# A change to a kernel

A Trainium2 kernel in Tile. Each change is traced through the code before it is run; then its result is given, and at the end why.

## The inputs

From the reference program:

~~~python
D_MODEL = 1024
BATCH = 1
SEQ = 1024
DEPTH = 2
DEC_BATCH = 8
DEC_SEQ = 4
PAST_LEN = 4096
PAGE_SIZE = 128
F32 = jnp.float32
HEAD_DIM = 64
ROT_DIM = HEAD_DIM // 4
ROPE_THETA = 500000.0
BLOCK = 128
A_Q_HEADS = 8
A_KV_HEADS = 2
A_GROUP = A_Q_HEADS // A_KV_HEADS
A_WINDOW = 128
B_DILATIONS = ((128, 1), (512, 4), (2048, 16))
N_B_GROUPS = 3
B_Q_HEADS = 8
B_KV_HEADS = 2
B_GROUP = B_Q_HEADS // B_KV_HEADS
A_QW = A_Q_HEADS * HEAD_DIM
A_KW = A_KV_HEADS * HEAD_DIM
B_QW = N_B_GROUPS * B_Q_HEADS * HEAD_DIM
B_KW = N_B_GROUPS * B_KV_HEADS * HEAD_DIM
MIX0 = A_QW + B_Q_HEADS * HEAD_DIM
IN0 = A_QW + 2 * A_KW + B_QW + 2 * B_KW + MIX0
C_HEADS = 4
C_HEAD_DIM = 256
MIX1 = C_HEADS * C_HEAD_DIM
IN1 = 5 * MIX1 + 2 * C_HEADS
CHUNK = 128
DN_ALPHA = (2 * DEPTH) ** 0.25
DN_BETA = (8 * DEPTH) ** -0.25
LN_EPS = 1e-5
MH_EPS = 1e-6
NEG_INF = -1e30
N_EVEN = (DEPTH + 1) // 2
N_ODD = DEPTH // 2
kernel_name = 'hybrid_swa_dilated_mlstm_deepnorm_step'
~~~

The reference program's inputs, by name, type and shape:

~~~text
x_prompt: float32 [1, 1024, 1024]
x_sample: float32 [8, 4, 1024]
cache_a_kv: float32 [1, 8, 128, 2, 2, 64]
cache_b0_kv: float32 [1, 8, 128, 2, 2, 64]
cache_b1_kv: float32 [1, 8, 512, 2, 2, 64]
cache_b2_kv: float32 [1, 8, 2048, 2, 2, 64]
state_c_mem: float32 [1, 8, 4, 256, 256]
state_c_norm: float32 [1, 8, 4, 256]
state_c_max: float32 [1, 8, 4]
w_in0: float32 [1, 1024, 4096]
sinks0: float32 [1, 8]
w_out0: float32 [1, 1024, 1024]
w_in1: float32 [1, 1024, 5128]
b_gates1: float32 [1, 8]
mh_norm1: float32 [1, 1024]
w_out1: float32 [1, 1024, 1024]
ln_g: float32 [2, 1024]
ln_b: float32 [2, 1024]
~~~

## The kernel

This version passes the check below. Parts that the changes do not touch are left out, as marked.

~~~python
import numpy as np
import concourse.bass as bass
from concourse import mybir
F32 = mybir.dt.float32
F32R = mybir.dt.float32r
AF = mybir.ActivationFunctionType
OP = mybir.AluOpType
AX = mybir.AxisListType
PSUM = bass.MemoryType.PSUM
DRAM = bass.MemoryType.DRAM
TP, TS, T = 1024, 32, 1056
CH = ((0, 384), (384, 384), (768, 288))
DIL = (1, 1, 4, 16)
ROWS = (128, 128, 512, 2048)
CACHES = ('cache_a_kv', 'cache_b0_kv', 'cache_b1_kv', 'cache_b2_kv')
ALPHA = 4 ** 0.25
LN_EPS, MH_EPS = 1e-5, 1e-6
# ... lines 18 to 23 stand in the diff
    def load(self, out, in_):
        return self.nc.sync.dma_start(out, in_)
    def hi(self, out, in_, scale=1.0):
        return self.nc.scalar.activation(out, in_, AF.Copy, scale=scale)
    def lo(self, out, in_, hi, scale=1.0):
        if scale == 1.0:
            return self.nc.vector.tensor_tensor(out, in_, f(hi), OP.subtract)
        return self.nc.vector.scalar_tensor_tensor(out, in_, scale, f(hi), op0=OP.mult, op1=OP.subtract)
    def wtile(self, src):
        raw = self.wraw.tile([128, 1024], F32, tag="wraw", name="wr")
        self.load(raw, src.rearrange("p k c -> p (k c)"))
        wh = self.wsp.tile([128, 8, 128], F32R, tag="wh", name="wh")
        wl = self.wsp.tile([128, 8, 128], F32R, tag="wl", name="wl")
# ... lines 37 to 46 stand in the diff
                nc.tensor.matmul(ps[:, :n], wh[:, k, :], xh[:, k, :n], start=k == 0, stop=False)
# ... lines 48 to 57 stand in the diff
        t2 = self.tmp.tile([128, 384], F32, tag="rt2", name="rt2")
        cs = self.tmp.tile([128, 2, 384], F32, tag="rcs", name="rcs")
        self.load(cs[:, :, :n], self.A['rope'][:, :, t0:t0 + n])
        nc.vector.tensor_tensor(t1[:, :n], ps, cs[:, 0, :n], OP.mult)
        nc.vector.tensor_tensor(t2[0:64, :n], ps[64:128], cs[64:128, 1, :n], OP.mult)
        nc.vector.tensor_tensor(t2[64:128, :n], ps[0:64], cs[0:64, 1, :n], OP.mult)
        nc.vector.tensor_tensor(dst, t1[:, :n], t2[:, :n], OP.add)
    def proj_q(self, g):
        nc = self.nc
        dil = DIL[g]
        QH, QL, QS = self.QH[g], self.QL[g], self.QS[g]
        for j in range(4):
            sh = self.stage.tile([128, T], F32R, tag="sh", name="sh")
            sl = self.stage.tile([128, T], F32R, tag="sl", name="sl")
            qs = self.stage.tile([128, TS], F32, tag="qs", name="qs")
            def evac(c, t0, n, ps):
                src = ps
                if j == 3:
                    rr = self.tmp.tile([128, 384], F32, tag="rr", name="rr")
                    self.rope(rr[:, :n], ps, t0, n)
                    src = rr[:, :n]
                if c == 2:
                    nc.scalar.activation(qs, src[:, 256:288], AF.Copy, scale=0.125)
                    n = 256
                a, b = t0 // dil, (t0 + n) // dil
                def pv(ap):
                    if dil == 1:
                        return ap[:, t0:t0 + n]
                    return ap[:, :TP].rearrange("p (r n) -> p n r", r=dil)[:, a:b, :]
                s = src[:, :n]
                if dil > 1:
# ... lines 89 to 95 stand in the diff
            self.load(QS[r0:r0 + 128, :], qs)
    def proj_kv(self):
        nc, A, O = self.nc, self.A, self.O
# ... lines 99 to 111 stand in the diff
                self.lo(sl[:, :TP], KF[:, j, :TP], sh[:, :TP])
                r0 = 128 * ((j + 1) % 4)
# ... lines 114 to 136 stand in the diff
                for j in range(4):
                    sl_ = 128 * ((j + 1) % 4)
                    nc.tensor.transpose(tk[:m, sl_:sl_ + 128], KF[:, j, 128 * i:128 * i + m], self.ident)
                nc.scalar.activation(KV[:m, 0, :].rearrange("p (h d) -> p d h", h=8),
                                     tk[:m].rearrange("p (d h) -> p d h", h=8), AF.Copy)
                if i < 8:
                    vh = kt.tile([128, 512], F32R, tag="vh", name="vh")
                    vl = kt.tile([128, 512], F32R, tag="vl", name="vl")
# ... lines 145 to 160 left out
        Q1 = self.qp.tile([128, 4, 512], F32R, tag="Q1", name="Q1")
# ... lines 162 to 167 left out
        Q2 = self.qp.tile([65, 4, 512], F32R, tag="Q2", name="Q2")
# ... lines 169 to 176 left out
        src = self.KH.rearrange("(d h) t -> h d t", h=8)[2 * g + kv]
        K1 = self.kp.tile([128, TP], F32R, tag="K1", name="K1")
# ... lines 179 to 190 left out
        src = self.KL.rearrange("(d h) t -> h d t", h=8)[2 * g + kv]
        K2 = self.kp.tile([65, TP], F32R, tag="K2", name="K2")
# ... lines 193 to 221 left out
    def blocks(self, g, qb):
        prev = (g in (0, 1) and qb > 0) or (g == 2 and qb % 2 == 1)
        return ([(qb - 1, 1)] if prev else []) + [(qb, 0)]
    def stats(self, g, kv, hf, Q1, K1, ST):
# ... lines 226 to 235 stand in the diff
                    h = 2 * hp + u
                    q0 = 128 * (qb % 4)
                    nc.tensor.matmul(st[:, u, :], Q1[:, h, q0:q0 + 128], K1[:, w0:w0 + 256], start=True, stop=True)
# ... lines 239 to 246 stand in the diff
        nc.tensor.transpose(tr[:32, :128], ST, self.ident)
        NM = self.sm.tile([32, 128], F32R, tag="NM", name="NM")
        nc.scalar.activation(NM, tr[:32, :128], AF.Copy, scale=-1.0)
        self.load(dst.rearrange("h (b q) -> (h b) q", q=128), f(NM))
    def scores(self, g, kv, hf, Q1, Q2, K1, K2, V, emit):
        nc = self.nc
        for qb in range(4 * hf, 4 * hf + 4):
            q0 = 128 * (qb % 4)
            bl = self.blocks(g, qb)
            av = self.pp.tile([66, 512], F32, tag="av", name="av")
            for bi, (kb, kind) in enumerate(bl):
                sc = self.pp.tile([128, 512], F32, tag="sc", name="sc")
# ... lines 259 to 277 left out
                self.hi(ph, p)
                self.lo(pl, p, ph)
                first, last = bi == 0, bi == len(bl) - 1
                nc.tensor.matmul(av, V[0][:, kb, :], ph, start=first, stop=False)
# ... lines 282 to 287 stand in the diff
        if g == 2:
            r, hf = qb // 2, qb % 2
            return OD.rearrange("p h (n r) -> p h n r", r=4)[:, :, 128 * hf:128 * hf + 128, r]
        return OD.rearrange("p h (n r) -> p h r n", r=16)[:, :, 2 * qb:2 * qb + 2, :]
# ... lines 292 to 295 left out
    def finish(self, OD, ty, kv, sink_nm=None):
# ... lines 297 to 310 left out
    def attn_a(self, kv):
        nc = self.nc
        K1, K2, V = self.k1_load(0, kv), self.k2_load(0, kv), self.v_load(0, kv)
        ST = self.sm.tile([128, 32], F32, tag="ST", name="ST")
# ... lines 315 to 321 stand in the diff
        OD = self.odp.tile([65, 4, TP], F32, tag="OD", name="OD")
        def emit(qb, av):
# ... lines 324 to 337 stand in the diff
        nrt = self.odp.tile([4, 3, TP], F32R, tag="OD", name="nr")
        nr = [nrt[:, i, :] for i in range(3)]
        for i in range(3):
            self.load(f(nr[i]), self.NMB[kv][i])
        c = nr[0]
        for i, dil in ((1, 4), (2, 16)):
            v = nr[i].rearrange("p (r n) -> p n r", r=dil)
            cv = c.rearrange("p (n r) -> p n r", r=dil)
            nc.vector.tensor_tensor(cv, f(cv), f(v), OP.min)
        for i, dil in ((1, 4), (2, 16)):
            v = nr[i].rearrange("p (r n) -> p n r", r=dil)
            cv = c.rearrange("p (n r) -> p n r", r=dil)
            nc.vector.tensor_copy(v, f(cv))
        for i in range(3):
            self.load(self.CM[kv][i], f(nr[i]))
    def attn_b(self, kv):
        nc = self.nc
        OD = self.odp.tile([65, 4, TP], F32, tag="OD", name="OD")
        for gi, g in enumerate((1, 2, 3)):
            K1, K2, V = self.k1_load(g, kv), self.k2_load(g, kv), self.v_load(g, kv)
            def emit(qb, av, g=g):
                o = self.od_view(OD, g, qb)
                a = self.av_view(av[0:65], g)
                if g == 1:
                    nc.vector.tensor_copy(o, a)
                elif g == 2:
                    nc.vector.tensor_tensor(o, a, o, OP.add)
                else:
                    for s in range(2):
                        nc.vector.tensor_tensor(o[:, :, s, :], a[:, :, s, :], o[:, :, s, :], OP.add)
# ... lines 368 to 374 stand in the diff
        sz = self.stage.tile([128, T], F32, tag="sh", name="sz")
        def evac(c, t0, n, ps):
# ... lines 377 to 383 stand in the diff
        QS = sp.tile([128, 8, 32], F32, tag="QS", name="QS")
        nc.gpsimd.memset(QS, 0.0)
        KS = sp.tile([128, 32], F32, tag="KS", name="KS")
        for kv in range(2):
# ... lines 388 to 391 left out
        sT = self.pp.tile([128, 512], F32, tag="sc", name="sT")
        so = sT[:, 0:256].rearrange("p (h t) -> p h t", h=8)
        if g < 2:
            KT = st.tile([128, 8, 128], F32, tag="KT", name="KT")
# ... lines 396 to 400 left out
                KT = st.tile([128, 2, 4, 128], F32, tag="KT", name="KT")
# ... lines 402 to 410 left out
        tr = self.pp.tile([128, 2, 256], F32, tag="tr", name="trs")
# ... lines 412 to 415 left out
        mk = self.masks[:, 0 if g < 2 else 1, :]
# ... lines 417 to 426 left out
        nc, A = self.nc, self.A
        for c in range(2):
            nc.vector.tensor_scalar(sM[:, c, :], sM[:, c, :], rec[:, c:c + 1], None, op0=OP.mult)
        pT = self.pp.tile([128, 512], F32, tag="sc", name="pT")
# ... lines 431 to 441 left out
            VC = st.tile([128, 8, 128], F32, tag="KT", name="VC")
# ... lines 443 to 448 left out
                VC = st.tile([128, 2, 4, 128], F32, tag="KT", name="VC")
# ... lines 450 to 457 left out
        for kv in range(2):
# ... lines 459 to 461 left out
    def sample_attn(self):
        nc = self.nc
        with self.tc.tile_pool(name="smp", bufs=1) as sp, self.tc.tile_pool(name="smt", bufs=4) as st:
# ... lines 465 to 504 left out
        st = self.sm2.tile([128, 2, 6], F32, tag="lst", name="lst")
# ... lines 506 to 528 left out
        kv, h4 = h // 4, h % 4
# ... lines 530 to 540 left out
        for c, (t0, n) in enumerate(CH):
            self.hi(M[c][0][:, j, :n], z[:, t0:t0 + n], 0.5)
            self.lo(M[c][1][:, j, :n], z[:, t0:t0 + n], M[c][0][:, j, :n], 0.5)
    def load_wo(self, src, wp):
        wh, wl = [], []
        for k in range(8):
            raw = self.wraw.tile([128, 1024], F32, tag="wraw", name="wr")
            self.load(raw, src[:, k, :])
            h = wp.tile([128, 1024], F32R, tag=f"oh{k}", name="oh")
            l = wp.tile([128, 1024], F32R, tag=f"ol{k}", name="ol")
            self.hi(h, raw)
            self.lo(l, raw, h)
            wh.append(h)
            wl.append(l)
        return wh, wl
# ... lines 556 to 571 stand in the diff
                        nc.tensor.matmul(ps[:m], ml[:, k, off:off + m], wh[k][:, ns], start=False, stop=False)
                        nc.tensor.matmul(ps[:m], mh[:, k, off:off + m], wl[k][:, ns], start=False, stop=k == 7)
                    nc.vector.scalar_tensor_tensor(r[:m, ns], xr[:m, ns], ALPHA, ps[:m], op0=OP.mult, op1=OP.add)
                y = xr
                self.layer_norm(m, i, r, lnp[:, 0, :], lnp[:, 1, :], y, lp)
                consume(i, m, y)
    def layer0(self):
        nc, tc, A, O = self.nc, self.tc, self.A, self.O
# ... lines 580 to 591 left out
        self.FD = [[dt(f"FD{t}{i}", [4, TP]) for i in range(2)] for t in range(2)]
        self.SZ = [dt(f"SZ{j}", [128, T]) for j in range(8)]
        self.X1 = dt("X1", [T, 1024])
        self.VS = self.cst.tile([32, 512], F32, name="VSs")
# ... lines 596 to 641 stand in the diff
                tags = (("x2", self.x2p), ("0", self.xp), ("1", self.xp))
                self.XT1 = []
                def consume(i, m, y):
                    self.load(self.X1[128 * i:128 * i + m], y[:m])
                    c, off = i // 3, 128 * (i % 3)
                    if i % 3 == 0:
                        tg, pool = tags[c]
                        self.XT1.append(tuple(pool.tile([128, 8, CH[c][1]], F32R, tag=f"x{u}{tg}", name=f"x1{u}{c}")
# ... lines 650 to 656 stand in the diff
                        ks = slice(4 * hf, 4 * hf + 4)
                        self.hi(xh[:, ks, off:off + m], tr[:, :, :m])
                        self.lo(xl[:, ks, off:off + m], tr[:, :, :m], xh[:, ks, off:off + m])
                self.out_proj(M, W, A['xtok'], lnp, consume)
    def gates(self):
        nc, tc, A, O = self.nc, self.tc, self.A, self.O
        dp = self.dram
        GR = self.GR = dp.tile([2, 4, T], F32, name="GR")
        DCd = dp.tile([4, 16], F32, name="DCd")
        with tc.tile_pool(name="gt", bufs=1) as gp:
# ... lines 667 to 680 left out
                ps = self.pp.tile([128, 512], F32, tag="pj", name="pg")
# ... lines 682 to 729 left out
            tr = self.pp.tile([128, 512], F32, tag="tr", name="trg")
# ... lines 731 to 743 left out
    def token_tail(self, h, i, m, num, so, em, mixf, SZ, t0):
# ... lines 745 to 751 left out
        t = self.ms.tile([128, 256], F32, tag="ht", name="ht")
        nc.vector.scalar_tensor_tensor(t[:m], so[:m], 1.0, num[:m, 0:256], op0=OP.add, op1=OP.mult)
        st = self.ms.tile([128, 6], F32, tag="hst", name="hst")
# ... lines 755 to 758 left out
        nc.vector.tensor_scalar(mv[:m, 1:2], mv[:m, 1:2], c, c, op0=OP.mult, op1=OP.mult)
        rs, nb = self.rstd(m, mv, MH_EPS, "h")
        nc.vector.tensor_scalar(w[:m, 2:3], rs[:m], c, None, op0=OP.mult)
        nc.scalar.activation(t[:m], t[:m], AF.Identity, scale=w[:m, 2:3], bias=nb[:m])
# ... lines 763 to 803 stand in the diff
            self.load(raw, A['w1vo'][h][:, k:k + 2, :].rearrange("p k c -> p (k c)"))
            vh = self.vo.tile([128, 2, 512], F32R, tag="voh", name="voh")
            vl = self.vo.tile([128, 2, 512], F32R, tag="vol", name="vol")
# ... lines 807 to 815 stand in the diff
            xh, xl = self.XT1[c]
            ps = self.pp.tile([128, 512], F32, tag="pj", name="pvo")
            for k in range(8):
                vh, vl = wv[k // 2][0][:, k % 2, :], wv[k // 2][1][:, k % 2, :]
                nc.tensor.matmul(ps[:m], xh[:, k, off:off + m], vh, start=k == 0, stop=False)
                nc.tensor.matmul(ps[:m], xl[:, k, off:off + m], vh, start=False, stop=False)
                nc.tensor.matmul(ps[:m], xh[:, k, off:off + m], vl, start=False, stop=k == 7)
            V = self.ms.tile([128, 258], F32, tag="V", name="V")
            nc.gpsimd.memset(V[:, 256:258], 1.0)
# ... lines 825 to 835 stand in the diff
            kw = self.ms.tile([128, 256], F32, tag="kw", name="kw")
            nc.scalar.activation(kw[:m], tk[:m, 0:256], AF.Copy, scale=self.TM[:m, i, 4 + h:5 + h])
            num = self.pp.tile([128, 512], F32, tag="av", name="num")
            nc.tensor.matmul(num[:m, 0:257], SP[:m, :m], V[:m, 0:257], start=True, stop=i == 0)
# ... lines 840 to 846 stand in the diff
                    if i == 0:
                        nc.vector.tensor_copy(C[:, k, 0:257], U[:, 0:257])
                    else:
                        nc.vector.scalar_tensor_tensor(C[:, k, 0:257], C[:, k, 0:257], self.DC[:, h, i:i + 1],
                                                       U[:, 0:257], op0=OP.mult, op1=OP.add)
                if i == 7:
                    self.load(O['cmemp'][h].rearrange("(k p) v -> p k v", p=128), C[:, :, 0:256])
                    nc.vector.tensor_copy(self.NC[:, 64 + 2 * h:66 + 2 * h], C[:, :, 256])
            else:
                QP = self.ms.tile([128, 2, 9, 32], F32, tag="QP", name="QP", bufs=1)
# ... lines 857 to 885 stand in the diff
        with tc.tile_pool(name="l1c", bufs=1) as lc:
            self.TM = lc.tile([128, 9, 12], F32, name="TM")
            self.DC = lc.tile([128, 4, 16], F32, name="DC")
            self.NC = lc.tile([128, 72], F32, name="NC")
            self.mhg = lc.tile([128, 8], F32, name="mhg")
            self.load(self.mhg, A['mhg'])
            self.caus = lc.tile([128, 160], F32, name="caus")
            self.load(self.caus, A['caus'])
            self.seqm = lc.tile([32, 8], F32, name="seqm")
# ... lines 895 to 906 stand in the diff
            nc.vector.tensor_copy(NR, tr[:72, 0:128])
            self.load(O['cnorms'].rearrange("s h (k p) -> (s h k) p", p=128), NR[0:64])
            self.load(O['cnormp'].rearrange("h (k p) -> (h k) p", p=128), NR[64:72])
    def out1(self):
        nc, tc, A, O = self.nc, self.tc, self.A, self.O
# ... lines 912 to 914 left out
        with tc.tile_pool(name="wo1", bufs=1) as wp:
# ... lines 916 to 925 left out
            with tc.tile_pool(name="lnc1", bufs=1) as lc:
# ... lines 927 to 931 left out
    def shift_caches(self):
        for g in range(4):
            R = ROWS[g]
            for s in range(8):
                n = (R - 4) * 256 // 16
                src = self.A[CACHES[g]][s, 4:R].rearrange("r c -> (r c)").rearrange("(a n) -> a n", n=n)
                dst = self.O['kvs'][g][s, 0:R - 4].rearrange("r k c -> (r k c)").rearrange("(a n) -> a n", n=n)
                self.load(dst, src)
    def body(self):
        nc, tc = self.nc, self.tc
        with tc.tile_pool(name="dram", bufs=1, space=DRAM) as self.dram, \
                tc.tile_pool(name="cst", bufs=1) as self.cst, \
                tc.tile_pool(name="sm2", bufs=2) as self.sm2, \
                tc.tile_pool(name="wraw", bufs=2) as self.wraw, \
                tc.tile_pool(name="xp", bufs=1) as self.xp, \
                tc.tile_pool(name="psum", bufs=2, space=PSUM) as pp:
            class PP:
                nb = {"pj": 2, "sc": 2, "av": 1, "st": 2, "tr": 1}
                def tile(s, shape, dt, tag, name):
                    return pp.tile(shape, dt, tag=tag, name=name, bufs=s.nb[tag])
            self.pp = PP()
            self.ident = self.cst.tile([128, 128], F32, name="ident")
# ... lines 954 to 966 stand in the diff
    d = {}
    x = np.concatenate([a['x_prompt'][0], a['x_sample'].reshape(TS, 1024)], 0)
    d['xtok'] = c(x)
# ... lines 970 to 973 left out
    def heads(first):
# ... lines 975 to 994 left out
    for g, name in enumerate(CACHES):
        ca = a[name][0]
        R = ROWS[g]
# ... lines 998 to 1010 left out
    d['w1f'] = c(np.stack([tiles(o + 128 * j + np.arange(128)) for o in (0, 1024, 4096) for j in range(8)]))
# ... lines 1012 to 1035 left out
    rope = np.zeros((128, 2, T), np.float32)
    rope[:, 0] = np.repeat(np.concatenate([co, co]), 8, axis=0)
    rope[:, 1] = np.repeat(np.concatenate([si, -si]), 8, axis=0)
    d['rope'] = rope
# ... lines 1040 to 1048 stand in the diff
    nn = np.arange(32)[None]
    tt, ss = (tok % 4)[:, None], (tok // 4)[:, None]
    ma = np.concatenate([np.where(kk >= tt, 0, NEG), np.where((nn // 4 == ss) & (nn % 4 <= tt), 0, NEG)], 1)
    mb = np.concatenate([np.zeros((128, 128)), np.where(nn == tok[:, None], 0, NEG)], 1)
# ... lines 1053 to 1058 left out
def build(tc, a, o):
    A = dict(a)
    A['kt'] = [a[f'kt{g}'] for g in range(4)]
    A['vc'] = [a[f'vc{g}'] for g in range(4)]
    O = dict(o)
# ... lines 1064 to 1086 left out
~~~

## The check

Each version is built for the chip and then run in the instruction-level simulator with its race detector on. The run must end, and the outputs must be finite and agree with the reference within bounds. A version can fail by a data race, a semaphore race, a deadlock, NaN or inf, wrong values, a read of memory that it has not written, or a refusal by the build. The simulator fills memory that was never written with NaN and refuses most reads of bytes that still belong to an earlier tile. Tile gives a tile its slot at its first write; tiles of one tag take their slots in the order in which the code first writes them, while other ready work may be reordered; a deadlock over slots is found when the kernel is built.

## Change 1, to the kernel above

~~~diff
--- before.py
+++ after.py
@@ -18,6 +18,21 @@
 NEG = -1e30
 def f(ap):
     return ap.bitcast(F32)
+def weave(*streams):
+    live = [[g, 0.0, tot] for g, tot in streams]
+    while live:
+        for x in sorted(live, key=lambda x: x[1] / x[2]):
+            try:
+                w = next(x[0])
+            except StopIteration:
+                live.remove(x)
+                break
+            if w is not None:
+                x[1] += w
+                break
+def run(g):
+    for _ in g:
+        pass
 class Builder:
     def __init__(self, tc, A, O):
         self.tc, self.nc, self.A, self.O = tc, tc.nc, A, O
@@ -37,10 +52,11 @@
         self.hi(wh.rearrange("p k c -> p (k c)"), raw)
         self.lo(wl.rearrange("p k c -> p (k c)"), raw, wh.rearrange("p k c -> p (k c)"))
         return wh, wl
-    def proj_feat(self, src, X, evac):
-        nc = self.nc
-        wh, wl = self.wtile(src)
-        for c, (t0, n) in enumerate(CH):
+    def proj_feat(self, src, X, evac, W=None, chunks=(0, 1, 2)):
+        nc = self.nc
+        wh, wl = W or self.wtile(src)
+        for c in chunks:
+            t0, n = CH[c]
             ps = self.pp.tile([128, 512], F32, tag="pj", name="pj")
             xh, xl = X[c]
             for k in range(8):
@@ -48,10 +64,7 @@
                 nc.tensor.matmul(ps[:, :n], wh[:, k, :], xl[:, k, :n], start=False, stop=False)
                 nc.tensor.matmul(ps[:, :n], wl[:, k, :], xh[:, k, :n], start=False, stop=k == 7)
             evac(c, t0, n, ps[:, :n])
-    def split_x(self, c, k, raw, X):
-        n = CH[c][1]
-        self.hi(X[c][0][:, k, :n], raw)
-        self.lo(X[c][1][:, k, :n], raw, X[c][0][:, k, :n])
+            yield n * 0.0102
     def rope(self, dst, ps, t0, n):
         nc = self.nc
         t1 = self.tmp.tile([128, 384], F32, tag="rt1", name="rt1")
@@ -89,7 +102,7 @@
                     s = s.rearrange("p (n r) -> p n r", r=dil)
                 self.hi(pv(sh), s, 0.125)
                 self.lo(pv(sl), s, pv(sh), 0.125)
-            self.proj_feat(self.A['w0f'][4 + 4 * g + j], self.X0, evac)
+            yield from self.proj_feat(self.A['w0f'][4 + 4 * g + j], self.X0, evac)
             r0 = 128 * ((j + 1) % 4)
             self.load(QH[r0:r0 + 128, :], f(sh[:, :TP]))
             self.load(QL[r0:r0 + 128, :], f(sl[:, :TP]))
@@ -99,13 +112,34 @@
         tc = self.tc
         with tc.tile_pool(name="kvp", bufs=1) as kp, tc.tile_pool(name="kvt", bufs=2) as kt:
             KF = kp.tile([128, 4, T], F32, name="KF")
+            xraw = lambda: kp.tile([128, 2, 384], F32, tag="xraw", name="xraw", bufs=4)
+            W = []
+            def load_w(j):
+                raw = kp.tile([128, 1024], F32, tag="kwr", name="kwr", bufs=2)
+                self.load(raw, A['w0f'][j].rearrange("p k c -> p (k c)"))
+                wh = kp.tile([128, 8, 128], F32R, tag="kwh", name="kwh", bufs=4)
+                wl = kp.tile([128, 8, 128], F32R, tag="kwl", name="kwl", bufs=4)
+                self.hi(wh.rearrange("p k c -> p (k c)"), raw)
+                self.lo(wl.rearrange("p k c -> p (k c)"), raw, wh.rearrange("p k c -> p (k c)"))
+                W.append((wh, wl))
+            for c, (t0, n) in enumerate(CH):
+                for k in range(0, 8, 2):
+                    if c == 0 and k == 2:
+                        load_w(0)
+                    raw = xraw()
+                    self.load(raw[:, :, :n], A['xT'][:, k:k + 2, t0:t0 + n])
+                    self.hi(self.X0[c][0][:, k:k + 2, :], raw[:, :, :n])
+                    self.lo(self.X0[c][1][:, k:k + 2, :], raw[:, :, :n], self.X0[c][0][:, k:k + 2, :])
+                for j in range(4):
+                    if c == 0 and j:
+                        load_w(j)
+                    def evac(c, t0, n, ps):
+                        if j == 3:
+                            self.rope(KF[:, 3, t0:t0 + n], ps, t0, n)
+                        else:
+                            nc.scalar.activation(KF[:, j, t0:t0 + n], ps, AF.Copy)
+                    run(self.proj_feat(None, self.X0, evac, W[j], (c,)))
             for j in range(4):
-                def evac(c, t0, n, ps):
-                    if j == 3:
-                        self.rope(KF[:, 3, t0:t0 + n], ps, t0, n)
-                    else:
-                        nc.scalar.activation(KF[:, j, t0:t0 + n], ps, AF.Copy)
-                self.proj_feat(A['w0f'][j], self.X0, evac)
                 sh = self.stage.tile([128, T], F32R, tag="sh", name="sh")
                 sl = self.stage.tile([128, T], F32R, tag="sl", name="sl")
                 self.hi(sh[:, :TP], KF[:, j, :TP])
@@ -114,23 +148,25 @@
                 self.load(self.KH[r0:r0 + 128, :], f(sh[:, :TP]))
                 self.load(self.KL[r0:r0 + 128, :], f(sl[:, :TP]))
                 self.load(self.KS[r0:r0 + 128, :], KF[:, j, TP:T])
-            wvh = kp.tile([128, 8, 512], F32R, name="wvh")
-            wvl = kp.tile([128, 8, 512], F32R, name="wvl")
+            wv = []
             for k in range(0, 8, 2):
-                raw = self.wraw.tile([128, 1024], F32, tag="wraw", name="wr")
+                raw = kp.tile([128, 1024], F32, tag="kwr", name="kwr", bufs=2)
                 self.load(raw, A['w0v'][:, k:k + 2, :].rearrange("p k c -> p (k c)"))
-                h = wvh[:, k:k + 2, :].rearrange("p k c -> p (k c)")
-                self.hi(h, raw)
-                self.lo(wvl[:, k:k + 2, :].rearrange("p k c -> p (k c)"), raw, h)
+                vh = kp.tile([128, 2, 512], F32R, tag="kwh", name="wvh", bufs=4)
+                vl = kp.tile([128, 2, 512], F32R, tag="kwl", name="wvl", bufs=4)
+                self.hi(vh.rearrange("p k c -> p (k c)"), raw)
+                self.lo(vl.rearrange("p k c -> p (k c)"), raw, vh.rearrange("p k c -> p (k c)"))
+                wv.append((vh, vl))
             for i in range(9):
                 m = 128 if i < 8 else 32
                 c, off = i // 3, 128 * (i % 3)
                 xh, xl = self.X0[c]
                 ps = self.pp.tile([128, 512], F32, tag="pj", name="pj")
                 for k in range(8):
-                    nc.tensor.matmul(ps[:m], xh[:, k, off:off + m], wvh[:, k, :], start=k == 0, stop=False)
-                    nc.tensor.matmul(ps[:m], xl[:, k, off:off + m], wvh[:, k, :], start=False, stop=False)
-                    nc.tensor.matmul(ps[:m], xh[:, k, off:off + m], wvl[:, k, :], start=False, stop=k == 7)
+                    vh, vl = wv[k // 2][0][:, k % 2, :], wv[k // 2][1][:, k % 2, :]
+                    nc.tensor.matmul(ps[:m], xh[:, k, off:off + m], vh, start=k == 0, stop=False)
+                    nc.tensor.matmul(ps[:m], xl[:, k, off:off + m], vh, start=False, stop=False)
+                    nc.tensor.matmul(ps[:m], xh[:, k, off:off + m], vl, start=False, stop=k == 7)
                 KV = kt.tile([128, 2, 512], F32, tag="KV", name="KV")
                 nc.scalar.activation(KV[:m, 1, :], ps[:m], AF.Copy)
                 tk = self.pp.tile([128, 512], F32, tag="tr", name="tk")
@@ -226,10 +262,10 @@
         nc = self.nc
         for qb in range(4 * hf, 4 * hf + 4):
             prev = len(self.blocks(g, qb)) > 1
-            if g == 3:
-                w0, mk = (128 * qb, 2) if qb % 2 == 0 else (128 * qb - 128, 3)
-            else:
-                w0, mk = (128 * qb - 128, 0) if prev else (128 * qb, 1)
+            own = 128 if prev or (g == 3 and qb % 2) else 0
+            w0 = 128 * qb - own
+            c0, n = (0, 256) if prev else (own, 128)
+            mk = self.maskq[:, 256:384] if g == 3 else self.maskq[:, 256 - n:256]
             for hp in range(2):
                 st = self.pp.tile([128, 2, 256], F32, tag="st", name="st")
                 for u in range(2):
@@ -239,8 +275,9 @@
                 for u in range(2):
                     h = 2 * hp + u
                     junk = self.sm.tile([128, 256], F32, tag="junk", name="junk")
-                    nc.vector.tensor_tensor_reduce(junk, st[:, u, :], self.maskq[:, mk, :], 1.0, -3e38,
+                    nc.vector.tensor_tensor_reduce(junk[:, :n], st[:, u, c0:c0 + n], mk, 1.0, -3e38,
                                                    OP.add, OP.max, ST[:, 8 * h + qb:8 * h + qb + 1])
+            yield 0.45
     def neg_rows(self, ST, dst):
         nc = self.nc
         tr = self.pp.tile([128, 512], F32, tag="tr", name="trm")
@@ -282,6 +319,7 @@
                 nc.tensor.matmul(av, V[1][:, kb, :], ph, start=False, stop=False)
                 nc.tensor.matmul(av, V[0][:, kb, :], pl, start=False, stop=last)
             emit(qb, av)
+            yield 1.1 * len(bl)
     def od_view(self, OD, g, qb):
         if g in (0, 1):
             return OD[:, :, 128 * qb:128 * qb + 128]
@@ -315,7 +353,7 @@
         Q1s = []
         for hf in range(2):
             Q1 = self.q1_load(0, kv, hf)
-            self.stats(0, kv, hf, Q1, K1, ST)
+            yield from self.stats(0, kv, hf, Q1, K1, ST)
             Q1s.append(Q1)
         nc.vector.tensor_tensor(ST, ST, self.sinkb[:, 32 * kv:32 * kv + 32], OP.max)
         self.neg_rows(ST, self.NMA[kv])
@@ -324,14 +362,14 @@
             nc.vector.tensor_copy(self.od_view(OD, 0, qb), self.av_view(av[0:65], 0))
         for hf in range(2):
             Q2 = self.q2_load(0, kv, hf, self.NMA[kv])
-            self.scores(0, kv, hf, Q1s[hf], Q2, K1, K2, V, emit)
+            yield from self.scores(0, kv, hf, Q1s[hf], Q2, K1, K2, V, emit)
         self.finish(OD, 0, kv, self.NMA[kv])
     def attn_b_stats(self, g, kv):
         K1 = self.k1_load(g, kv)
         ST = self.sm.tile([128, 32], F32, tag="ST", name="ST")
         for hf in range(2):
             Q1 = self.q1_load(g, kv, hf)
-            self.stats(g, kv, hf, Q1, K1, ST)
+            yield from self.stats(g, kv, hf, Q1, K1, ST)
         self.neg_rows(ST, self.NMB[kv][g - 1])
     def attn_b_max(self, kv):
         nc = self.nc
@@ -368,7 +406,7 @@
             for hf in range(2):
                 Q1 = self.q1_load(g, kv, hf)
                 Q2 = self.q2_load(g, kv, hf, self.CM[kv][g - 1])
-                self.scores(g, kv, hf, Q1, Q2, K1, K2, V, emit)
+                yield from self.scores(g, kv, hf, Q1, Q2, K1, K2, V, emit)
         self.finish(OD, 1, kv)
     def proj_z0(self, j):
         nc = self.nc
@@ -377,7 +415,7 @@
             th = self.tmp.tile([128, 384], F32, tag="rt1", name="th")
             nc.scalar.activation(th[:, :n], ps, AF.Tanh, scale=0.5)
             nc.vector.scalar_tensor_tensor(sz[:, t0:t0 + n], th[:, :n], 1.0, ps, op0=OP.add, op1=OP.mult)
-        self.proj_feat(self.A['w0f'][20 + j], self.X0, evac)
+        yield from self.proj_feat(self.A['w0f'][20 + j], self.X0, evac)
         self.load(self.SZ[j], sz)
     def sample_group(self, g, sp, st):
         nc, A = self.nc, self.A
@@ -556,16 +594,16 @@
     def out_proj(self, M, W, xres, lnp, consume):
         nc = self.nc
         wh, wl = W
-        with self.tc.tile_pool(name="lnp", bufs=2) as lp:
+        with self.tc.tile_pool(name="lnp", bufs=3) as lp:
             for i in range(9):
                 m = 128 if i < 8 else 32
                 c, off = i // 3, 128 * (i % 3)
                 mh, ml = M[c]
                 xr = lp.tile([128, 1024], F32, tag="xr", name="xr")
                 self.load(xr[:m], xres[128 * i:128 * i + m])
-                r = lp.tile([128, 1024], F32, tag="r", name="r")
+                r = xr
                 for n in range(2):
-                    ps = self.pp.tile([128, 512], F32, tag="pj", name="py")
+                    ps = self.pp.tile([128, 512], F32, tag=("pj", "sc")[n], name="py")
                     ns = slice(512 * n, 512 * n + 512)
                     for k in range(8):
                         nc.tensor.matmul(ps[:m], mh[:, k, off:off + m], wh[k][:, ns], start=k == 0, stop=False)
@@ -596,46 +634,54 @@
         self.OS = self.cst.tile([128, 8, 32], F32, name="OSs")
         self.X0 = [(self.xp.tile([128, 8, n], F32R, tag=f"xh{c}", name=f"xh{c}"),
                     self.xp.tile([128, 8, n], F32R, tag=f"xl{c}", name=f"xl{c}")) for c, (t0, n) in enumerate(CH)]
-        for c, (t0, n) in enumerate(CH):
-            for k in range(0, 8, 2):
-                raw = self.wraw.tile([128, 2, 384], F32, tag="wraw", name="xr")
-                self.load(raw[:, :, :n], A['xT'][:, k:k + 2, t0:t0 + n])
-                self.hi(self.X0[c][0][:, k:k + 2, :], raw[:, :, :n])
-                self.lo(self.X0[c][1][:, k:k + 2, :], raw[:, :, :n], self.X0[c][0][:, k:k + 2, :])
-        with tc.tile_pool(name="stage", bufs=1) as self.stage, tc.tile_pool(name="tmp", bufs=1) as self.tmp:
+        with tc.tile_pool(name="stage", bufs=1, side="right") as self.stage, \
+                tc.tile_pool(name="tmp", bufs=1, side="right") as self.tmp:
             self.proj_kv()
             with tc.tile_pool(name="qp", bufs=2) as self.qp, tc.tile_pool(name="kp", bufs=2) as self.kp, \
                     tc.tile_pool(name="vp", bufs=2) as self.vp, tc.tile_pool(name="ppool", bufs=2) as self.ppool, \
                     tc.tile_pool(name="odp", bufs=1) as self.odp, tc.tile_pool(name="sm", bufs=1) as self.sm:
-                self.maskq = self.sm.tile([128, 4, 256], F32, name="maskq")
+                self.maskq = self.sm.tile([128, 384], F32, name="maskq")
                 self.load(self.maskq, A['maskq'])
                 self.sinkb = self.sm.tile([128, 64], F32, name="sinkb")
                 self.load(self.sinkb, A['sinkb'])
                 self.sinkc = self.sm.tile([32, 2], F32, name="sinkc")
                 self.load(self.sinkc, A['sinkc'])
-                self.proj_q(0)
-                self.attn_a(0)
-                self.attn_a(1)
-                for g in (1, 2, 3):
-                    self.proj_q(g)
-                for kv in range(2):
+                run(self.proj_q(0))
+                self.done = 0
+                def projections():
                     for g in (1, 2, 3):
-                        self.attn_b_stats(g, kv)
-                    self.attn_b_max(kv)
-                for kv in range(2):
-                    self.attn_b(kv)
-                for j in (0, 1, 2, 3, 4, 5, 6, 7):
-                    self.proj_z0(j)
-        self.sample_attn()
+                        yield from self.proj_q(g)
+                        self.done = g
+                def attention():
+                    for kv in range(2):
+                        yield from self.attn_a(kv)
+                    for g in (1, 2):
+                        while self.done < g:
+                            yield None
+                        for kv in range(2):
+                            yield from self.attn_b_stats(g, kv)
+                weave((projections(), 129), (attention(), 62))
+                def gate_path():
+                    for j in range(8):
+                        yield from self.proj_z0(j)
+                def attention_b():
+                    for kv in range(2):
+                        yield from self.attn_b_stats(3, kv)
+                        self.attn_b_max(kv)
+                    for kv in range(2):
+                        yield from self.attn_b(kv)
+                weave((gate_path(), 86), (attention_b(), 85))
     def out0(self):
         nc, tc, A = self.nc, self.tc, self.A
         M = [(self.xp.tile([128, 8, n], F32R, tag=f"xh{c}", name=f"mh{c}"),
               self.xp.tile([128, 8, n], F32R, tag=f"xl{c}", name=f"ml{c}")) for c, (t0, n) in enumerate(CH)]
         with tc.tile_pool(name="wo", bufs=1) as wp:
-            W = self.load_wo(A['wo0'], wp)
-            with tc.tile_pool(name="mp", bufs=1) as self.mp:
+            with tc.tile_pool(name="mp", bufs=2) as self.mp:
+                self.sample_attn()
+                W = self.load_wo(A['wo0'], wp)
                 for j in range(8):
                     self.merge0(j, M)
+            self.x2p = tc.alloc_tile_pool(name="x2p", bufs=1, side="right")
             with tc.tile_pool(name="lnc", bufs=1) as lc:
                 lnp = lc.tile([128, 2, 1024], F32, name="lnp")
                 self.load(lnp, A['ln'][0].partition_broadcast(128))
@@ -650,7 +696,7 @@
                                               for u in "hl"))
                     xh, xl = self.XT1[c]
                     for hf in range(2):
-                        tr = self.pp.tile([128, 4, 128], F32, tag="tr", name="trx")
+                        tr = self.pp.tile([128, 4, 128], F32, tag="st", name="trx")
                         for k in range(4):
                             kk = 4 * hf + k
                             nc.tensor.transpose(tr[:, k, :m], y[:m, 128 * kk:128 * kk + 128], self.ident[:m, :m])
@@ -763,41 +809,36 @@
         tr = self.pp.tile([128, 4, 128], F32, tag="tr", name="trh")
         for k in range(2):
             nc.tensor.transpose(tr[:, k, :m], t[:m, 128 * k:128 * k + 128], self.ident[:m, :m])
-            nc.vector.scalar_tensor_tensor(mixf[:, k, t0:t0 + m], tr[:, k, :m], self.mhg[:, 2 * h + k:2 * h + k + 1],
+            nc.vector.scalar_tensor_tensor(mixf[:, k, :m], tr[:, k, :m], self.mhg[:, 2 * h + k:2 * h + k + 1],
                                            SZ[:, k, t0:t0 + m], op0=OP.mult, op1=OP.mult)
-    def mlstm_head(self, h):
-        nc, A, O = self.nc, self.A, self.O
-        QT = self.xp.tile([128, 2, T], F32, tag="xh2", name="QT")
-        QW = self.hp.tile([128, 2, T], F32, tag="QW", name="QW")
-        KT = self.xp.tile([128, 2, T], F32, tag="xl2", name="KTh")
-        SZ = self.hp.tile([128, 2, T], F32, tag="SZ", name="SZ")
-        NC2 = self.hp.tile([128, 2, T], F32, tag="mixf", name="ngcw")
-        NG, CW = NC2[:, 0, :], NC2[:, 1, :]
-        self.load(NG, self.GR[0, h].partition_broadcast(128))
-        self.load(CW, self.GR[1, h].partition_broadcast(128))
-        PW = self.hp.tile([128, 8, 128], F32, tag="PW", name="PW")
-        for i in range(8):
-            nc.vector.scalar_tensor_tensor(PW[:, i, :], NG[:, 128 * i:128 * i + 128], self.TM[:, i, h:h + 1],
-                                           self.caus[:, 0:128], op0=OP.add, op1=OP.min)
-        nc.scalar.activation(PW, PW, AF.Exp)
-        PS = self.ms.tile([32, 32], F32, tag="PS", name="PS")
-        nc.vector.scalar_tensor_tensor(PS, NG[:32, TP:T], self.TM[:32, 8, h:h + 1], self.caus[:32, 128:160],
-                                       op0=OP.add, op1=OP.min)
-        nc.scalar.activation(PS, PS, AF.Exp)
+    def proj_head(self, h):
+        nc, A = self.nc, self.A
+        if h % 2:
+            QT = self.xp.tile([128, 2, T], F32, tag="xl2", name="QT")
+        else:
+            QT = self.hp.tile([128, 2, T], F32, tag="QT", name="QT", bufs=1)
+        KT = self.hp.tile([128, 2, T], F32, tag="KTh", name="KTh")
+        self.heads[h] = [QT, KT]
         for k in range(2):
             def evq(c, t0, n, ps):
                 nc.scalar.activation(QT[:, k, t0:t0 + n], ps, AF.Copy)
-                nc.vector.tensor_tensor(QW[:, k, t0:t0 + n], ps, CW[:, t0:t0 + n], OP.mult)
             def evk(c, t0, n, ps):
                 nc.scalar.activation(KT[:, k, t0:t0 + n], ps, AF.Copy, scale=1 / 16)
-            self.proj_feat(A['w1f'][2 * h + k], self.XT1, evq)
-            self.proj_feat(A['w1f'][8 + 2 * h + k], self.XT1, evk)
+            yield from self.proj_feat(A['w1f'][2 * h + k], self.XT1, evq)
+            yield from self.proj_feat(A['w1f'][8 + 2 * h + k], self.XT1, evk)
+    def proj_gate(self, h):
+        nc, A = self.nc, self.A
+        SZ = self.xp.tile([128, 2, T], F32, tag="xh2", name="SZ")
+        self.heads[h].append(SZ)
         for k in range(2):
             def evz(c, t0, n, ps):
                 th = self.ms.tile([128, 384], F32, tag="ht", name="zth")
                 nc.scalar.activation(th[:, :n], ps, AF.Tanh, scale=0.5)
                 nc.vector.scalar_tensor_tensor(SZ[:, k, t0:t0 + n], th[:, :n], 1.0, ps, op0=OP.add, op1=OP.mult)
-            self.proj_feat(A['w1f'][16 + 2 * h + k], self.XT1, evz)
+            yield from self.proj_feat(A['w1f'][16 + 2 * h + k], self.XT1, evz)
+    def chunks_head(self, h):
+        nc, A, O = self.nc, self.A, self.O
+        QT, KT, SZ = self.heads[h]
         wv = []
         for k in range(0, 8, 2):
             raw = self.wraw.tile([128, 1024], F32, tag="wraw", name="wr")
@@ -807,9 +848,8 @@
             self.hi(vh.rearrange("p k c -> p (k c)"), raw)
             self.lo(vl.rearrange("p k c -> p (k c)"), raw, vh.rearrange("p k c -> p (k c)"))
             wv.append((vh, vl))
-        mixf = self.hp.tile([128, 2, T], F32, tag="mixf", name="mixf")
-        C = self.hp.tile([128, 2, 258], F32, tag="C", name="C")
-        for i in range(9):
+        C = self.hp.tile([128, 2, 258], F32, tag="C", name="C", bufs=1)
+        for i in (8, 0, 1, 2, 3, 4, 5, 6, 7):
             m = 128 if i < 8 else 32
             t0 = 128 * i
             c, off = i // 3, 128 * (i % 3)
@@ -825,11 +865,23 @@
             nc.scalar.activation(V[:m, 0:256], ps[:m, 0:256], AF.Copy)
             so = self.ms.tile([128, 256], F32, tag="so", name="so")
             nc.scalar.activation(so[:m], ps[:m, 256:512], AF.Tanh, scale=0.5)
+            yield 5.2
+            G = self.ms.tile([128, 2, 128], F32, tag="G", name="G")
+            for u in range(2):
+                self.load(G[:, u, :m], self.GR[u, h, t0:t0 + m].partition_broadcast(128))
+            PW = self.ms.tile([128, 128], F32, tag="PW", name="PW")
+            nc.vector.scalar_tensor_tensor(PW[:m, :m], G[:m, 0, :m], self.TM[:m, i, h:h + 1],
+                                           self.caus[:m, 0:128] if i < 8 else self.caus[:m, 128:160],
+                                           op0=OP.add, op1=OP.min)
+            nc.scalar.activation(PW[:m, :m], PW[:m, :m], AF.Exp)
+            QW = self.ms.tile([128, 2, 128], F32, tag="QW", name="QW")
+            nc.vector.tensor_tensor(QW[:, :, :m], QT[:, :, t0:t0 + m],
+                                    G[:, 1, :m].unsqueeze(1).to_broadcast([128, 2, m]), OP.mult)
             S = self.pp.tile([128, 512], F32, tag="sc", name="S")
             for k in range(2):
                 nc.tensor.matmul(S[:m, :m], KT[:, k, t0:t0 + m], QT[:, k, t0:t0 + m], start=k == 0, stop=k == 1)
             SP = self.ms.tile([128, 128], F32, tag="SP", name="SP")
-            nc.vector.tensor_tensor(SP[:m, :m], S[:m, :m], PW[:, i, :] if i < 8 else PS, OP.mult)
+            nc.vector.tensor_tensor(SP[:m, :m], S[:m, :m], PW[:m, :m], OP.mult)
             tk = self.pp.tile([128, 512], F32, tag="tr", name="tkk")
             for k in range(2):
                 nc.tensor.transpose(tk[:m, 128 * k:128 * k + 128], KT[:, k, t0:t0 + m], self.ident)
@@ -840,7 +892,7 @@
             if i < 8:
                 if i:
                     for k in range(2):
-                        nc.tensor.matmul(num[:, 0:257], QW[:, k, t0:t0 + 128], C[:, k, 0:257], start=False, stop=k == 1)
+                        nc.tensor.matmul(num[:, 0:257], QW[:, k, :], C[:, k, 0:257], start=False, stop=k == 1)
                 for k in range(2):
                     U = self.pp.tile([128, 512], F32, tag="st", name="U")
                     nc.tensor.matmul(U[:, 0:257], kw[:, 128 * k:128 * k + 128], V[:, 0:257], start=True, stop=True)
@@ -857,29 +909,31 @@
                 nc.gpsimd.memset(QP, 0.0)
                 for k in range(2):
                     d = QP[:, k].rearrange("p s t -> p (s t)")[:, 0:288].rearrange("p (s u) -> p s u", u=36)[:, :, 0:4]
-                    nc.vector.tensor_copy(d, QW[:, k, TP:T].rearrange("p (s t) -> p s t", t=4))
-                kwm = self.ms.tile([32, 4, 256], F32, tag="kwm", name="kwm", bufs=1)
+                    nc.vector.tensor_copy(d, QW[:, k, :m].rearrange("p (s t) -> p s t", t=4))
+                kwm = self.ms.tile([32, 2, 256], F32, tag="kwm", name="kwm", bufs=1)
                 for s in range(8):
-                    if s % 4 == 0:
-                        nc.vector.tensor_tensor(kwm, kw[:32].unsqueeze(1).to_broadcast([32, 4, 256]),
-                                                self.seqm[:, s:s + 4].unsqueeze(2).to_broadcast([32, 4, 256]), OP.mult)
+                    if s % 2 == 0:
+                        nc.vector.tensor_tensor(kwm, kw[:32].unsqueeze(1).to_broadcast([32, 2, 256]),
+                                                self.seqm[:, s:s + 2].unsqueeze(2).to_broadcast([32, 2, 256]), OP.mult)
                     Cs = self.cp.tile([128, 2, 257], F32, tag="Cs", name="Cs")
                     self.load(Cs[:, :, 0:256], A['cmem'][s, h].rearrange("(k p) v -> p k v", p=128))
                     nc.vector.tensor_copy(Cs[:, :, 256], self.nT[:, s, h, :])
                     for k in range(2):
                         nc.tensor.matmul(num[:32, 0:257], QP[:, k, s, :], Cs[:, k, 0:257], start=False,
                                          stop=s == 7 and k == 1)
-                    Cn = Cs
                     for k in range(2):
                         U = self.pp.tile([128, 512], F32, tag="st", name="Us")
-                        nc.tensor.matmul(U[:, 0:257], kwm[:, s % 4, 128 * k:128 * k + 128], V[:32, 0:257],
+                        nc.tensor.matmul(U[:, 0:257], kwm[:, s % 2, 128 * k:128 * k + 128], V[:32, 0:257],
                                          start=True, stop=True)
-                        nc.vector.scalar_tensor_tensor(Cn[:, k, 0:257], Cs[:, k, 0:257], self.DC[:, h, 8 + s:9 + s],
+                        nc.vector.scalar_tensor_tensor(Cs[:, k, 0:257], Cs[:, k, 0:257], self.DC[:, h, 8 + s:9 + s],
                                                        U[:, 0:257], op0=OP.mult, op1=OP.add)
-                    self.load(O['cmems'][s, h].rearrange("(k p) v -> p k v", p=128), Cn[:, :, 0:256])
-                    nc.vector.tensor_copy(self.NC[:, 8 * s + 2 * h:8 * s + 2 * h + 2], Cn[:, :, 256])
+                    self.load(O['cmems'][s, h].rearrange("(k p) v -> p k v", p=128), Cs[:, :, 0:256])
+                    nc.vector.tensor_copy(self.NC[:, 8 * s + 2 * h:8 * s + 2 * h + 2], Cs[:, :, 256])
+                    yield 1.7
+            mixf = self.ms.tile([128, 2, 128], F32, tag="mixf", name="mixf")
             self.token_tail(h, i, m, num, so, self.TM[:m, i, 8 + h:9 + h], mixf, SZ, t0)
-        self.load(self.MX[h].rearrange("k p t -> p k t"), mixf)
+            self.load(self.MX[h][:, :, t0:t0 + m].rearrange("k p t -> p k t"), mixf[:, :, :m])
+            yield 3.2
     def layer1(self):
         nc, tc, A, O = self.nc, self.tc, self.A, self.O
         self.MX = self.dram.tile([4, 2, 128, T], F32, name="MX")
@@ -895,12 +949,15 @@
             self.load(self.seqm, A['seqm'])
             self.nT = lc.tile([128, 8, 4, 2], F32, name="nT")
             self.load(self.nT, A['nT'])
-            with tc.tile_pool(name="wsp1", bufs=2) as self.wsp:
+            if True:
                 self.gates()
-                with tc.tile_pool(name="hp", bufs=1) as self.hp, tc.tile_pool(name="vo", bufs=4) as self.vo, \
+                with tc.tile_pool(name="hp", bufs=2) as self.hp, tc.tile_pool(name="vo", bufs=4) as self.vo, \
                         tc.tile_pool(name="ms", bufs=2) as self.ms, tc.tile_pool(name="cp", bufs=3) as self.cp:
+                    self.heads = {}
+                    run(self.proj_head(0))
                     for h in range(4):
-                        self.mlstm_head(h)
+                        run(self.proj_gate(h))
+                        weave(*([(self.proj_head(h + 1), 43)] if h < 3 else []), (self.chunks_head(h), 90))
             tr = self.pp.tile([128, 512], F32, tag="tr", name="trn")
             nc.tensor.transpose(tr[:72, 0:128], self.NC, self.ident)
             NR = lc.tile([72, 128], F32, name="NR")
@@ -954,13 +1011,14 @@
             self.load(self.ident, self.A['ident'])
             self.mhalf = self.cst.tile([128, 1], F32, name="mhalf")
             nc.vector.memset(self.mhalf, -0.5)
-            with tc.tile_pool(name="wsp", bufs=2) as self.wsp:
-                self.layer0()
-            with tc.tile_pool(name="x2p", bufs=1) as self.x2p:
-                self.out0()
-                self.layer1()
-                self.shift_caches()
-                self.out1()
+            self.wsp = tc.alloc_tile_pool(name="wsp", bufs=2)
+            self.layer0()
+            self.out0()
+            self.layer1()
+            self.wsp.release()
+            self.shift_caches()
+            self.out1()
+            self.x2p.release()
 def arrays(inp):
     c = np.ascontiguousarray
     a = {k: np.asarray(v) for k, v in inp.items()}
@@ -1040,9 +1098,8 @@
     q, k = np.arange(128)[:, None], np.arange(128)[None, :]
     own = np.where(k <= q, 0, NEG)
     prev = np.where(k >= q, 0, NEG)
-    no = np.full((128, 128), NEG)
     own2 = np.where((k <= q) & (k // 64 == q // 64), 0, NEG)
-    mq = np.stack([np.concatenate(z, 1) for z in ((prev, own), (own, no), (own2, no), (no, own2))], 1)
+    mq = np.concatenate([prev, own, own2], 1)
     d['maskq'] = mq.astype(np.float32)
     tok = np.arange(128) % 32
     kk = np.arange(128)[None]
~~~

### Trace

1. Hunks in order.
- `weave` and `run` drive generators. `proj_feat` becomes one, with optional `W` and `chunks`, yielding after `evac`. `split_x` goes.
- `proj_kv`: X is loaded per chunk through `xraw` (4 slots). Weights use `kwr` (2) and `kwh`/`kwl` (4), and V weights reuse those tags.
- `stats`: mask becomes [128, 384], with width `n` and offset `c0`. `scores`, `attn_a`, `attn_b_stats`, `attn_b` and `proj_z0` yield.
- `out_proj`: `r = xr`, three slots, PSUM tags `pj`/`sc`. `trx` moves from tag `tr` to `st`.
- `layer0`: right-side `stage`/`tmp`, two weaves. `sample_attn` moves into `out0`. `x2p` goes to the right side.
- mLSTM: split into `proj_head`, `proj_gate` and `chunks_head`. Chunk 8 goes first, with per-chunk G, PW, QW and `mixf`.
- `body`: `wsp` is held through `layer1`. `arrays` builds the narrower mask.

2. Does `weave` end? It runs the least advanced stream; a `None` moves on to the next in the sorted list, and StopIteration removes the stream and re-sorts. Attention yields None only while `self.done < g`. The projections never yield None, so `done` reaches 3 and attention needs at most 2. It terminates.

3. Late binding in closures: `evac` in `proj_q` reads `j`, `sh`, `sl`, `qs`, and `evq` reads `k`. These are locals of a generator suspended inside `yield from` of the same trip, so they hold the right values. `def emit(qb, av, g=g)` fixes g. In `proj_kv`, `run(...)` drains `proj_feat` before `j` moves.

4. `proj_kv`, first trips: c=0, k=0 loads and splits X; at k=2 `load_w(0)` appends W[0]; j=1, 2, 3 load before use, so `W[j]` exists. `kwh` then holds four live tiles. At c=1 and c=2 no load happens. Do the V tiles block? `wvh` number 0 takes W[0]'s slot, whose last reader is the c=2, j=0 projection, earlier in code. Every `W[j]` has ended by then. `kwr` tiles are read at once by `hi` and `lo`. `vh[:, k % 2, :]` with `wv[k // 2]` gives row k. Shapes: [128, 8, 128] and [128, 2, 512] are both 4096 bytes.
Space: 16896 + 12288 + 8192 + 32768 = 70144 for kvp, 16384 for kvt, 16256 for stage and tmp, 92160 for xp, wraw and wsp, a few KiB for cst. About 200000 bytes of about 208 KiB.

5. Mask cases. g=0, qb=0: `own`=0, w0=0, c0=0, n=128, mk = columns 128:256 = own. g=0, qb=7: own=128, w0=768, n=256, mk = 0:256 = prev, own. g=2, qb=6: no prev, w0=768, the matmul reads 768:1024, n=128. g=3, qb=7: own=128, w0=768, `c0, n = (own, 128)`, so the own block is reduced under own2. g=3, qb=6: w0=768, c0=0. The removed columns were all NEG and could not win the maximum, so this agrees with the old form. K1 holds 1024 columns; none is passed.

6. Do woven streams fight over a slot? In weave 1, projections use `stage`, printed `tmp` tags, `wraw`, `wsp` and `pj`; attention uses qp, kp, vp, ppool, odp, sm and the `st`, `sc`, `av`, `tr` banks. `pj` is evacuated before each yield. `av` has one slot and `emit` precedes `yield 1.1 * len(bl)`. Reads of `QH[g]` for g=1, 2 follow `self.done = g`; weave 2 starts after all projections. `attn_b_max(kv)` follows stats of groups 1, 2 and 3. `finish` and the loaders are not printed. No printed tile is waited on by both streams in opposite orders.

7. `out_proj`: `r = xr` makes `scalar_tensor_tensor(r[:m, ns], xr[:m, ns], ...)` elementwise in place. Half n=0 writes 0:512 and half n=1 reads 512:1024, so no written value is reread. `layer_norm` then gets r and y as one tile. Its body is mostly left out; a normalisation from statistics followed by elementwise steps tolerates that. XT1[1] takes `xh0` at i=3, after M[0]'s reads at i=0..2.

8. mLSTM tiles. Even heads hold QT in hp (one slot); odd heads use xp tag `xl2`, 9216 bytes against 8448. Head 2's QT is first written during `chunks_head(1)`, when head 0 is complete; head 3's follows head 1 likewise. KTh has two slots. SZ in `xh2` is written by `run(self.proj_gate(h))`, after `chunks_head(h-1)` drained. XT1 lies in `xhx2`, `xh0`, `xh1`, so `xh2` and `xl2` carry only the finished M[2].

9. Chunk 8 first: is C read unwritten? C is touched only under `if i < 8`; i=0 copies into it and i=1 is the first to read it. For i=8, `num` starts with stop False, and s=7, k=1 stops it. `num` stays open over `yield 1.7`, but only `chunks_head` uses tag `av`, and the woven `proj_head` writes `pj`; as the Trainium skill states for PSUM, the `first_mm` clear reaches only its own 2 KiB bank. `kwm` refills at s even and is indexed s % 2, so seqm columns s and s+1 match. G fills `[:, u, :m]` and only `:m` is read. `QW[:, k, :]` is read whole only for i<8, where m=128. `mixf[:, :, :m]` is stored per chunk, and nine stores cover T.

10. Layer 1 space in bytes: xp 67584, wraw 8192, wsp 16384, x2p 24576, lc about 2464, hp 8448 + 16896 + 2080 = 27424, vo 32768, ms about 22080, cp 6240. That is 207712. cst shows ident 512, VSs 2048, OSs 1024 and mhalf 32: 3616, giving 211328. This leaves about 1,500 bytes for sm2 and unseen cst tiles against about 212,800. If `masks` (1280) were in cst, sm2 would need to stay within about 220. Where `masks` is allocated is not printed, so no overflow follows from the lines. The halved `kwm` and single-slot C, QT and QP are sized for this limit.

11. `out0`: wo 65536, mp doubled, and smp/smt open inside it. `merge0`'s tiles are unprinted, so the total cannot be formed. In `out_proj`: 92160 + 65536 + 8192 + 12288 + 24576 = 202752 plus cst and sm2, which fits. Pool order: `wsp` is last on the left when released, and `x2p` is alone on the right after stage and tmp close. `gates` may use `self.wsp`, which still exists.

12. Weighing: no ordering, shape or value fault was found. The riskiest new access is QT and SZ in `xl2`/`xh2` under weaving, closed by `weave` draining `chunks_head(h)` before the next `proj_gate`. The remaining doubt is a build refusal for space in layer 1 or in `out0`. The forecast is a pass.

Verdict before the run: it passes the check (chance of passing: 80 in 100).

### Result

The version passed the check.

## Why change 1 passed

A near version deadlocked:

~~~text
DeadlockException: Deadlock detected!
Tile QP_11232 (needed by I-11233, InstMemset from kernel.py::905) is waiting for a slot of tag 'QP' (without tag= or offset=, a tile's tag is its name) of pool 'ms' (bufs=1); all of that tag's slots are held by QP_9791.
Tile Cs_9863 (needed by I-9865, InstTensorCopy from kernel.py::916) is waiting for a slot of tag 'Cs' (without tag= or offset=, a tile's tag is its name) of pool 'cp' (bufs=3); all of that tag's slots are held by Cs_9797, Cs_9836, Cs_9850.
[cut]
~~~

From that version to this one (the hunks that bear on the fault; 7 others are left out):

~~~diff
--- before.py
+++ after.py
@@ -818,6 +819,5 @@
             QT = self.hp.tile([128, 2, T], F32, tag="QT", name="QT", bufs=1)
         KT = self.hp.tile([128, 2, T], F32, tag="KTh", name="KTh")
-        SZ = self.xp.tile([128, 2, T], F32, tag="xh2", name="SZ")
-        self.heads[h] = QT, KT, SZ
+        self.heads[h] = [QT, KT]
         for k in range(2):
             def evq(c, t0, n, ps):
@@ -827,4 +827,8 @@
             yield from self.proj_feat(A['w1f'][2 * h + k], self.XT1, evq)
             yield from self.proj_feat(A['w1f'][8 + 2 * h + k], self.XT1, evk)
+    def proj_gate(self, h):
+        nc, A = self.nc, self.A
+        SZ = self.xp.tile([128, 2, T], F32, tag="xh2", name="SZ")
+        self.heads[h].append(SZ)
         for k in range(2):
             def evz(c, t0, n, ps):
@@ -952,7 +956,7 @@
                     self.heads = {}
                     run(self.proj_head(0))
-                    for h in range(3):
-                        weave((self.proj_head(h + 1), 65), (self.chunks_head(h), 90))
-                    run(self.chunks_head(3))
+                    for h in range(4):
+                        run(self.proj_gate(h))
+                        weave(*([(self.proj_head(h + 1), 43)] if h < 3 else []), (self.chunks_head(h), 90))
             tr = self.pp.tile([128, 512], F32, tag="tr", name="trn")
             nc.tensor.transpose(tr[:72, 0:128], self.NC, self.ident)
~~~

The fragile place is `SZ`, written into tag `xh2` of `xp`, a pool with `bufs=1`, and read by `token_tail` in every trip of `chunks_head`. Here `proj_gate(h)` creates and writes it, called by `run(self.proj_gate(h))` after the weave that drained `chunks_head(h - 1)`. Every reader of the old tile therefore stands earlier in the code than the new tile's first write. `proj_head(h + 1)`, still woven, writes of the three per-head tiles only `QT` and `KTh`, whose slots are free by then.

In the near version `proj_head(h + 1)` also wrote `SZ`, from about 43 of 65, while `chunks_head(h)` was near 59 of 90 and still had `SZ` to read. The write waits for the old readers. Each blocked `evz` call keeps its `pj` bank, so two of them hold both; later `pvo` tiles of `chunks_head(h)` need `pj`, so those readers never come.

The part of the message that is shown does not name `SZ`. It names `QP` and `Cs`, whose waiting writes, a memset and a copy from `self.nT`, need no stuck result. Likely they ran ahead and filled one and three slots, so they are symptoms. The deciding rule, tiles of one tag first written in code order, is the check's; the slot counts come from the code.

On a chip. No chip run of this version is shown, and a pass in the simulator leaves that open.

The trace in hindsight. The forecast was right. Step 8 decided it: `xh2` and `xl2` are free when rewritten, and step 12 names the closing line, the drain of `chunks_head(h)` before the next `proj_gate`. That is exactly what the near version lacked. The sums recount: 70144 in step 4, 207712 in step 10, 202752 in step 11. The pass settles the space doubts of steps 10 and 11, which rested on unprinted `cst`, `sm2` and `merge0` tiles, and the doubt of step 7 about the left-out `layer_norm` body with input and output in one tile, as far as the simulator's check goes.

To carry over. When two streams are woven, list each single-slot tag that one stream writes for the next trip and check that every reader of the old tile in the other stream stands earlier in the code. The part of a slot deadlock message that is shown may name only run-ahead tiles, so look for the tile that blocks a shared tag such as `pj`.
